# A change to a kernel

A Trainium2 kernel in raw Bass. Each change is traced through the code before it is run; then its result is given, and at the end why.

## The inputs

From the reference program:

~~~python
D_MODEL = 1024
BATCH = 1
SEQ = 1024
DEPTH = 2
N_MIXERS = 2
PLE_DIM = 256
CONV_DIM = D_MODEL
CONV_WIDTH = 31
HEAD_DIM = 64
HEADS_PER_GROUP = 8
DILATION_GROUPS = ((128, 1), (512, 4), (2048, 16))
N_GROUPS = len(DILATION_GROUPS)
QKV_DIM = N_GROUPS * HEADS_PER_GROUP * HEAD_DIM
ATTN_OUT_DIM = HEADS_PER_GROUP * HEAD_DIM
BLOCK = 128
ROPE_THETA = 500000.0
ROT_DIM = HEAD_DIM // 4
EPS = 1e-6
NEG_INF = -1e30
N_CONV_LAYERS = (DEPTH + 1) // 2
N_ATTN_LAYERS = DEPTH // 2
OUT_SCALE = (2.0 * DEPTH) ** -0.5
PLE_SCALE = 0.5
DEPTH_2 = 1
GRID_W = 64
NA_HEADS = 8
NA_HEAD_DIM = 64
NA_WIDTH = NA_HEADS * NA_HEAD_DIM
NA_ROWS = 8
NA_COLS = 16
RET_HEADS = 4
RET_QK_DIM = 64
RET_V_DIM = 2 * RET_QK_DIM
RET_QK_WIDTH = RET_HEADS * RET_QK_DIM
RET_V_WIDTH = RET_HEADS * RET_V_DIM
RET_CHUNK = 128
ROPE_BASE = 10000.0
MIX_WIDTH = NA_WIDTH + RET_V_WIDTH
IN_WIDTH = 3 * NA_WIDTH + 2 * RET_QK_WIDTH + 2 * RET_V_WIDTH
D_FF = 4 * D_MODEL
NEG = -1e30
F32 = jnp.float32
def setup_inputs(seed=0):
    out = dict(first_inputs(seed))
    for name, value in second_inputs(seed + 1).items():
        if name != "x":
            out[name + "_2"] = value
    return out
def setup_inputs(seed=0):
    import zlib
    import numpy as np
    out = dict(_drawn_inputs(seed))
    spreads = {}
    factors = {'norm_g': 8.0,
     'conv_dw_b': 6.37,
     'conv_ln_g': 8.0,
     'conv_ln_b': 8.0,
     'attn_q_norm': 8.0,
     'attn_k_norm': 8.0,
     'ple_norm_g': 64.0,
     'na_rpb_2': 200.0,
     'ret_norm_gain_2': 51.17,
     'norm_mix_2': 10.303,
     'norm_mlp_2': 51.744,
     'norm_final_2': 19.182}
    for name, (base, spread) in spreads.items():
        noise = np.random.default_rng([zlib.crc32(name.encode()), seed]).standard_normal(out[name].shape)
        drawn = base * np.exp(spread * noise) if base else spread * noise
        out[name] = __import__('jax').numpy.asarray(drawn.astype(out[name].dtype))
    for name, factor in factors.items():
        out[name] = (out[name] * factor).astype(out[name].dtype)
    return out
~~~

## The kernel

This version passes the check below. Parts that the changes do not touch are left out, as marked.

~~~python
from collections import defaultdict
from contextlib import ExitStack, contextmanager
import concourse.bass as bass
from concourse import mybir
F32 = mybir.dt.float32
F32R = mybir.dt.float32r
I32 = mybir.dt.int32
ALU = mybir.AluOpType
ACT = mybir.ActivationFunctionType
AX = mybir.AxisListType
P = 128
D = 1024
T = 1024
KT = D // P
HALF = 512
PLE_K = 2
CONV_W = 31
PAD = CONV_W - 1
HD = 64
ROT_HALF = HD // 8
PAIRS = 4
GROUPS = 3
BLOCKS = T // P
GRID_W = 64
NA_ROWS = 8
RET_HEADS = 4
# ... lines 27 to 29 left out
SCALE = HD**-0.5
# ... lines 31 to 33 left out
RPB_COLS = 2 * 16 - 1
RPB_ROW = RPB_COLS * GRID_W
RPB_HEAD = (2 * NA_ROWS - 1) * RPB_ROW
TWO_PI_PARTS = (6.28125, 0.0019350051879882812, 3.0199157663446e-07)
POOL_TAPS = 10
# ... lines 39 to 52 left out
NA_KEYS = [(0, 4, False), (0, 4, False), (0, 5, True), (1, 5, True), (2, 5, True), (3, 5, True),
           (4, 4, False), (4, 4, False)]
NA_ALL = 14
NA_INNER = 10
# ... lines 57 to 62 left out
        self.cd = 0
        self.ab = 0
    def now(self, name, back=0):
        at = self.base[name] - back
        for i, per in self.loops:
            at = i * per.get(name, 0) + at
        return at
    def next(self, name, n=1):
        self.base[name] += n
        return self.now(name)
# ... lines 73 to 83 left out
class Region:
    def __init__(self, nc, *spans):
        self.nc, self.spans = nc, [list(s) for s in spans]
    def take(self, name, shape, dt=F32):
        n = 4
        for x in shape[1:]:
            n *= x
        for span in self.spans:
            if span[1] - span[0] >= n:
                at = span[0]
                span[0] += -(-n // 32) * 32
                self.at = at
                return self.nc.alloc_sbuf_tensor_at(name, shape, dt, offset=at)
        raise ValueError(f"no room for {name}")
def build(nc, x, p, positions, vecs, dw, w, wp, rpb, decay, masks, na_masks, rot, mats, diffs, stats_dram, out):
    with ExitStack() as ctx:
# ... lines 100 to 103 left out
        S = Semaphores()
        base = -(-nc.sbuf_base // 64) * 64
        end = nc.sbuf_usable_end
        KB = 1024
# ... lines 108 to 113 left out
        HB = split_pair("HB", HB0, KT)
# ... lines 115 to 121 left out
        ones = rm.take("ones", [P, P])
# ... lines 123 to 125 left out
        eps = rm.take("eps", [P, 1])
# ... lines 127 to 132 left out
        def col(name, k=0, n=1):
            return vec[:, VEC[name] + k:VEC[name] + k + n]
        def dcol(name, k):
            return vec[:, bass.ds(k + VEC[name], 1)]
# ... lines 137 to 172 left out
        YS = split_pair("YS", HB0 + 32 * KB, PAIRS)
        rmix = Region(nc, (HA0, HB0), (free0, end))
        mix = rmix.take("mix", [P, KT, T])
        nqT, nkT, nvT = (rmix.take(n, [P, T]) for n in ("nqT", "nkT", "nvT"))
        nV = rmix.take("nV", [P, BLOCKS, P])
        na_mask = rmix.take("na_mask", [P, NA_ALL + NA_INNER, GRID_W])
        bias = [rmix.take(f"bias{h}", [P, NA_ALL + NA_INNER, GRID_W]) for h in range(2)]
        nO = rmix.take("nO", [P, BLOCKS, 2, HD])
        NK = 5 * P
        nsc = [rmix.take(f"nsc{i}", [P, NK]) for i in range(2)]
        npt = [rmix.take(f"npt{i}", [P, NK]) for i in range(2)]
# ... lines 184 to 199 stand in the diff
        OC = T - HD
        block = ctx.enter_context(nc.Block())
        UNITS = [(h, b) for h in range(2) for b in range(BLOCKS)]
        def attn_keys(g, b):
            own = (b, 1, P if g < 2 else 2 * P)
            if (g == 0 and b > 0) or (g == 1 and b % 2):
# ... lines 206 to 223 left out
        def _(sp):
            n = Tally()
            def weight_pair(t):
                for q in range(2):
                    sp.wait_ge(S[f"w_ready{q}"], n.now(f"w_ready{q}"))
# ... lines 229 to 233 left out
            sp.dma_start(ones[:, :], mats[0]).then_inc(S["ones_loaded"], 16)
# ... lines 235 to 238 left out
            sp.dma_start(ident[:, :], mats[1]).then_inc(S["ident_loaded"], 16)
            sp.dma_start(head_ones[:, :], mats[2]).then_inc(S["head_ones_loaded"], 16)
            sp.dma_start(perm[:, :], mats[3]).then_inc(S["perm_loaded"], 16)
# ... lines 242 to 249 left out
        def _(pool):
            n = Tally()
            def settle():
                pool.sem_inc(S["pool_settled"], 1)
# ... lines 254 to 309 left out
        def _(pe):
            n = Tally()
            def take_ab():
                b = n.ab
                n.ab ^= 1
                pe.wait_ge(S[f"ab_free{b}"], n.now(f"ab_free{b}"))
                n.next(f"ab_free{b}")
                return b
            def take_cd():
                b = n.cd
                n.cd ^= 1
                pe.wait_ge(S[f"cd_free{b}"], n.now(f"cd_free{b}"))
                n.next(f"cd_free{b}")
                return b
            def products(b, q, h, ks, w0=0, first=True, last=True):
                hi, lo = h
                for k in ks:
                    for step, (wt, act) in enumerate(((w_hi[q], hi), (w_hi[q], lo), (w_lo[q], hi))):
                        for c in range(2):
                            cols = slice(c * HALF, (c + 1) * HALF)
                            op = pe.matmul(AB[b][:, cols], wt[:, w0 + k, :], act[:, k, cols],
                                           start=(first and k == ks[0] and step == 0),
                                           stop=(last and k == ks[-1] and step == 2))
                return op
            def linear(q, h, pre=None):
                pe.wait_ge(S[f"w_ready{q}"], n.next(f"w_ready{q}"))
                b = take_ab()
                for k in range(KT):
                    if pre:
                        pre(k)
                    op = products(b, q, h, [k], first=(k == 0), last=(k == KT - 1))
                op.then_inc(S[f"lin_done{q}"], 1)
                return b
            def column_sums(src, m, b, first=True, last=True, ps=CD):
                for c in range(2):
                    cols = slice(c * HALF, (c + 1) * HALF)
                    op = pe.matmul(ps[b][:, cols], m[:, :], src[:, cols], start=first, stop=last)
                return op
# ... lines 348 to 403 left out
            def turn(src, count):
                b = take_cd()
                for c in range(count):
                    op = pe.transpose(CD[b][:, c * P:(c + 1) * P], src(c), ident[:, :])
                return b, op
# ... lines 409 to 447 left out
            def dilated(g, q):
# ... lines 449 to 452 left out
                for u in range(BLOCKS + 2):
# ... lines 454 to 475 left out
                    if u >= 2:
                        k0, nk, _ = attn_keys(g, u - 2)
                        pe.wait_ge(S["turned_copied"], n.next("turned_copied"))
                        for h in range(2):
                            for c in range(nk):
                                at = (h * nk + c) * P
# ... lines 482 to 495 left out
            def kv(q):
                linear_around(q ^ 1, KT // 2, lambda: head_squares("q"))
                linear_around(q, 3, lambda: head_squares("k"))
            def combine():
                pe.wait_ge(S["O_scaled"], n.next("O_scaled"))
                b = take_cd()
                for c in range(2):
# ... lines 503 to 508 left out
                    for i, (g, blk, dst, sel) in enumerate(todo):
                        op = pe.matmul(dst, O[:, g, blk, :], sel, start=(i == 0), stop=(i == len(todo) - 1),
                                       skip_group_check=True)
# ... lines 512 to 549 left out
            opening(0, HB)
            with n.loop(pe, PAIRS // 2, w_ready0=3, w_ready1=3, ab_free0=3, ab_free1=3, cd_free0=18, cd_free1=18,
                        scores_out=32, probs_ready=32, turned_copied=32, nO_scaled=2):
                def turn_out():
                    pe.wait_ge(S["nO_scaled"], n.next("nO_scaled"))
                    turn(lambda c: nO[:, c, :, :].rearrange("p h d -> p (h d)"), BLOCKS)[1] \
                        .then_inc(S["combined"], 1)
                for t in range(2):
                    linear(t ^ 1, HB)
                    if t == 1:
                        turn_out()
# ... lines 561 to 619 stand in the diff
            def down():
                def u_ready(k):
                    pe.wait_ge(S["u_ready"], n.next("u_ready"))
                linear(0, HB, pre=u_ready)
                for t in range(1, KT):
                    linear(t % 2, HB)
            opening(0, HA)
            for t in range(1, KT):
                linear(t % 2, HA)
            down()
            with n.loop(pe, FF_CHUNKS - 1, w_ready0=8, w_ready1=8, ab_free0=8, ab_free1=8, u_ready=KT):
# ... lines 631 to 635 left out
        def _(act):
            n = Tally()
            def settle():
                if n.loops:
                    act.sem_inc(S["act_settled"], 1)
            def after(name):
                act.wait_ge(S[name], n.next(name))
            def pass_ab(count=1):
                for _ in range(count):
                    n.next(f"ab_free{n.ab}")
                    n.ab ^= 1
            def after_ab():
                b = n.ab
                n.ab ^= 1
                act.wait_ge(S[f"ab_free{b}"], n.next(f"ab_free{b}"))
            def next_cd():
                b = n.cd
                n.cd ^= 1
                n.next(f"cd_free{b}")
                return b, S[f"cd_free{b}"]
            def next_ab():
                b = n.ab
                n.ab ^= 1
                n.next(f"ab_free{b}")
                return b, S[f"ab_free{b}"]
            def inverse_root(dst, b, scale, done, ps=CD, free="cd_free"):
                act.activation(dst, ps[b][:, :], ACT.Ln, scale=scale, bias=eps[:, :]).then_inc(S[f"{free}{b}"], 1)
                act.wait_ge(S[f"{free}{b}"], n.now(f"{free}{b}"))
                act.activation(dst, dst, ACT.Exp, scale=-0.5).then_inc(S[done], 1)
            def norm_stats():
                after("stats_done")
                b, _ = next_cd()
                inverse_root(rstd[:, :], b, 1.0 / D, "rstd_ready")
            def absorb(gain, hi, xs):
                settle()
                act.activation(hi, xs, ACT.Identity, scale=gain).then_inc(S["hi_ready"], 1)
# ... lines 672 to 692 left out
            def tap_products(u, c, part):
# ... lines 694 to 700 left out
                for j in range(TAP_ENDS[part], TAP_ENDS[part + 1]):
                    at = CONV_W - POOL_TAPS + j
# ... lines 703 to 705 left out
                    act.activation(tap_out[j % 2][:, :], ypad[u][:, at:at + T], ACT.Identity,
                                   scale=act_dw[:, at:at + 1]).then_inc(S["tap_product"], 1)
# ... lines 708 to 845 left out
            def roots(between=None):
                for name, src, root, dst in (("q", q_in, q_root, qT), ("k", k_in, k_root, kT)):
# ... lines 848 to 857 left out
                    b, _ = next_cd()
# ... lines 859 to 862 left out
            def pair(j, last):
# ... lines 864 to 869 left out
                for g in range(GROUPS):
# ... lines 871 to 875 left out
                    for src, dst in stats_moves(st[:, g], g, g):
                        act.dma_start(dst, src).then_inc(S["stats_stored"], 16)
# ... lines 878 to 883 left out
                act.activation(cw[:, 0, :], cw[:, 0, :], ACT.Exp).then_inc(S["share_ready"], 1)
# ... lines 885 to 888 left out
            with n.loop(act, PAIRS - 1, ab_free0=5, ab_free1=5, cd_free0=17, cd_free1=17, q_sum=3, k_sum=3,
                        q_gained=3, k_gained=3, scores_out=24,
                        v_turned=3, turned=24, unit_done=24, probs_ready=24, stats_stored=80, stats_seen=240,
# ... lines 892 to 895 left out
            act.wait_ge(S[f"cd_free{b}"], n.now(f"cd_free{b}"))
            for k in range(PAIRS):
                act.copy(YS[0][:, k, :], y_at[:, k, :]).then_inc(S["ys_hi"], 1)
# ... lines 899 to 902 left out
            def load_bias(pair):
                for h in range(2):
                    for d0, count, at in ((1, NA_ALL, 0), (3, NA_INNER, NA_ALL)):
                        for par in (1, 0):
                            row = (pair * 2 + h) * RPB_HEAD + ((d0 - par) * RPB_ROW + RPB_COLS // 2)
                            src = bass.AP(tensor=rpb.tensor, offset=row,
# ... lines 909 to 913 left out
            with n.loop(act, PAIRS // 2, ab_free0=3, ab_free1=3, cd_free0=18, cd_free1=18, scores_out=32, v_turned=2,
                        turned=32, unit_done=32, combined=2) as i:
                for t in range(2):
# ... lines 917 to 919 left out
                    pass_ab(3)
                    attention(lambda bq: NA_KEYS[bq][:2], nsc, npt, nV,
                              lambda h, bq, w: nst[:, h, w, bq:bq + 1])
                    if t == 0:
                        load_bias(pair + 1)
                    after("combined")
                    b, free = next_cd()
# ... lines 927 to 995 stand in the diff
            norm_stats()
            def up():
                for t in range(KT):
                    after_ab()
                    act.wait_ge(S["u_ready"], n.now("u_ready"))
                    n.next("u_ready")
                    act.activation(sq[:, :], ta[:, :], ACT.Square).then_inc(S["u_sq"], 1)
                    act.wait_ge(S["u_sq"], n.next("u_sq"))
                    act.copy(HB[0][:, t, :], sq[:, :]).then_inc(S["u_hi"], 1)
            with n.loop(act, FF_CHUNKS - 1, ab_free0=8, ab_free1=8, u_sq=KT, u_ready=KT):
                up()
                pass_ab(KT)
            up()
            act.wait_ge(S["u_ready"], n.now("u_ready"))
            for k in range(KT):
# ... lines 1011 to 1013 left out
                act.activation((sq, ta)[k % 2][:, :], X[:, k, :], ACT.Square).then_inc(S["sq_ready"], 1)
# ... lines 1015 to 1020 left out
        def _(dve):
            n = Tally()
            def after(name, count=1):
                dve.wait_ge(S[name], n.next(name, count))
            def next_ab():
                b = n.ab
                n.ab ^= 1
                n.next(f"ab_free{b}")
                return b, S[f"ab_free{b}"]
            def next_cd():
                b = n.cd
                n.cd ^= 1
                n.next(f"cd_free{b}")
                return b, S[f"cd_free{b}"]
            def settle():
                if n.loops:
                    dve.sem_inc(S["dve_settled"], 1)
            def step(op):
                op.then_inc(S["dve_step"], 1)
                dve.wait_ge(S["dve_step"], n.next("dve_step"))
            def absorb(gain, h, k, xs):
                after("hi_ready")
                dve.scalar_tensor_tensor(h[1][:, k, :], xs, gain, h[0][:, k, :].bitcast(F32), ALU.mult,
                                         ALU.subtract).then_inc(S["h_ready"], 1)
                after("sq_ready")
                dve.wait_ge(S["ssum_added"], n.now("ssum_added"))
# ... lines 1047 to 1064 left out
            def evacuate(dst, q, ps=None):
                after(f"lin_done{q}")
                b, free = next_ab()
                dve.tensor_tensor(dst, AB[b][:, :] if ps is None else ps(AB[b]),
                                  rstd[:, :] if ps is None else ps(rstd), ALU.mult).then_inc(free, 1)
                return b
# ... lines 1071 to 1233 left out
                dve.tensor_tensor(src[:, :], src[:, :], cosT[:, :], ALU.mult).then_inc(S["dve_step"], 1)
# ... lines 1235 to 1268 left out
            def pair(j, last):
# ... lines 1270 to 1304 left out
                dve.tensor_tensor(y_at[:, j, :], CD[b][:, :], y_at[:, j, :], ALU.mult).then_inc(free, 1)
                dve.wait_ge(free, n.now(f"cd_free{b}"))
# ... lines 1307 to 1309 left out
            with n.loop(dve, PAIRS - 1, ab_free0=5, ab_free1=5, cd_free0=17, cd_free1=17, lin_done0=5, lin_done1=5,
                        q_swapped=192, k_swapped=192, q_root_ready=3, k_root_ready=3, dve_step=34, scores_done=24,
                        turned=24, unit_done=24, stats_seen=240, share_ready=1, gate_silu=1, combined=1) as j:
                pair(j, last=False)
            pair(PAIRS - 1, last=True)
            for k in range(PAIRS):
                dve.wait_ge(S["ys_hi"], k + 1)
                dve.tensor_tensor(YS[1][:, k, :], y_at[:, k, :], YS[0][:, k, :].bitcast(F32),
                                  ALU.subtract).then_inc(S["ys_ready"], 1)
# ... lines 1319 to 1324 left out
            with n.loop(dve, PAIRS // 2, ab_free0=3, ab_free1=3, cd_free0=18, cd_free1=18, lin_done0=3, lin_done1=3,
                        bias_loaded=256, dve_step=6, scores_done=32, turned=32, unit_done=32):
                for t in range(2):
# ... lines 1328 to 1333 left out
                    def bias_of(h, bq):
                        k0, nk, inner = NA_KEYS[bq]
                        r0 = NA_ALL if inner else 2 * (k0 - bq) + 6
                        return bias[h][:, r0:r0 + 2 * nk, :].rearrange("p r c -> p (r c)")
                    attention(lambda bq: NA_KEYS[bq][:2], nsc, bias_of, lambda h, bq: nO[:, bq, h, :],
                              lambda h, bq, w: nst[:, h, w, bq:bq + 1])
                    for b in range(2):
                        dve.wait_ge(S[f"cd_free{b}"], n.now(f"cd_free{b}"))
                    step(dve.reciprocal(nst[:, :, 1, :], nst[:, :, 1, :]))
                    scale = nst[:, :, 1, :].rearrange("p h b -> p b h").unsqueeze(3)
                    dve.tensor_tensor(nO[:, :, :, :], nO[:, :, :, :], scale.to_broadcast([P, BLOCKS, 2, HD]),
                                      ALU.mult).then_inc(S["nO_scaled"], 1)
                    next_cd()
# ... lines 1347 to 1426 stand in the diff
            def up():
                for t in range(KT):
                    after(f"lin_done{t % 2}")
                    b, free = next_ab()
                    dve.scalar_tensor_tensor(ta[:, :], AB[b][:, :], 0.0, rstd[:, :], ALU.max,
                                             ALU.mult).then_inc(free, 1)
                    after("u_hi")
                    dve.tensor_tensor(HB[1][:, t, :], sq[:, :], HB[0][:, t, :].bitcast(F32),
                                      ALU.subtract).then_inc(S["u_ready"], 1)
            def down(t):
                after(f"lin_done{t % 2}")
                b, free = next_ab()
                dve.tensor_tensor(X[:, t, :], X[:, t, :], AB[b][:, :], ALU.add).then_inc(free, 1)
# ... lines 1440 to 1445 left out
            for t in range(KT + 1):
                if t < KT:
                    down(t)
                if t >= 1:
                    after("sq_ready")
                    dve.wait_ge(S["ssum_added"], n.now("ssum_added"))
                    dve.tensor_tensor(ssum[:, :], ssum[:, :], (sq, ta)[(t - 1) % 2][:, :],
                                      ALU.add).then_inc(S["ssum_added"], 1)
# ... lines 1454 to 1456 left out
            for k in DVE_OUT:
                dve.scalar_tensor_tensor(X[:, k, :], X[:, k, :], col("final", k), rstd[:, :], ALU.mult,
                                         ALU.mult).then_inc(S["out_ready"], 1)
def _tables():
# ... lines 1461 to 1467 left out
    row, c = i // GRID_W, i % GRID_W
    first = np.clip(c - 8, 0, GRID_W - 16)
    k = np.arange(GRID_W)
    seen = (k[None, :] >= first[:, None]) & (k[None, :] < first[:, None] + 16)
    rows = np.arange(-4, 6)
# ... lines 1473 to 1475 left out
    na_masks = np.where(np.concatenate([every, inner], axis=1), 0, NEG).astype(f32)
    inv = 1.0 / (f32(10000.0) ** (np.arange(0, HD, 2, dtype=f32) / f32(HD)))
    ang = (inv.astype(f32)[i % HD % (HD // 2)][:, None] * np.arange(T, dtype=f32)[None, :]).astype(f32)
    rot = np.stack([np.cos(ang.astype(np.float64)), np.sin(ang.astype(np.float64))]).astype(f32)
    def swap(half):
        m = np.zeros((P, P), f32)
        for o in range(P):
            d = o % HD
            if d < half:
                m[o + half, o] = -1.0
            elif d < 2 * half:
# ... lines 1487 to 1495 stand in the diff
    return masks, na_masks, rot, mats, diffs, inv_freq
def _layout(a):
    import numpy as np
    def tiles(m):
        kk, mm = m.shape
        return np.ascontiguousarray(m.reshape(kk // P, P, mm // P, P).transpose(2, 1, 0, 3))
    masks, na_masks, rot, mats, diffs, inv_freq = _tables()
    ci, ai, wi = tiles(a["conv_w_in"][0]), tiles(a["attn_w_in"][0]), tiles(a["w_in_2"][0])
# ... lines 1504 to 1506 left out
    ao = ao.reshape(4, 2, P, 4, P).transpose(0, 2, 1, 3, 4).reshape(4, P, KT, P)
    w = []
    for c in range(KT):
        w += [ci[c], ci[KT + c]] + ([ci[2 * KT + c - 1]] if c else [])
    w += [ci[3 * KT - 1]]
    w += list(tiles(a["conv_w_out"][0])) + list(ple[0])
    for j in range(PAIRS):
        w += [ai[k * 12 + g * 4 + j] for g in range(GROUPS) for k in range(3)] + [ai[36 + j]]
# ... lines 1515 to 1523 stand in the diff
    w = np.stack(w).reshape(N_W, P, KT * P)
    def cols(v):
        return v.reshape(-1, P).T
    vecs = np.concatenate(
        [cols(v) for v in (a["norm_g"][0], a["ple_norm_g"][0], a["norm_g"][1], a["ple_norm_g"][1], a["norm_mix_2"][0],
# ... lines 1529 to 1535 stand in the diff
        "positions": a["positions"],
        "vecs": vecs,
        "dw": a["conv_dw"][0].reshape(CONV_W, KT, P).transpose(2, 1, 0),
# ... lines 1539 to 1545 stand in the diff
def kernel(**inputs):
    import numpy as np
    from concourse import bacc
    from concourse.bass_utils import run_bass_kernel_spmd
    arrays = _layout({k: np.asarray(v) for k, v in inputs.items()})
    nc = bacc.Bacc("TRN2", target_bir_lowering=False, num_devices=1)
    args = {k: nc.dram_tensor(k + "_dram", v.shape, mybir.dt.from_np(v.dtype), kind="ExternalInput").ap()
# ... lines 1553 to 1558 left out
~~~

## The check

Each version is built for the chip and then run in the instruction-level simulator with its race detector on. The run must end, and the outputs must be finite and agree with the reference within bounds. A version can fail by a data race, a semaphore race, a deadlock, NaN or inf, wrong values, a read of memory that it has not written, or a refusal by the build. The simulator fills memory that was never written with NaN and refuses most reads of bytes that still belong to an earlier tile. The race detector takes semaphore waits and drains, with what follows from them, as order. Queue order serves between TensorE's matmuls and transposes, except in the row-tile case below; on another engine it does not order a compute instruction's write after an earlier compute instruction's read, whatever the distance. It also counts as data races, when nothing orders them, two engines on one PSUM bank and 32-partition quadrant, reads included; two matmuls from different row tiles of one tiling mode into one bank and quadrant; and two Pool instructions in which different Q7 cores both read or both write the same 16 partitions, the cores being counted from each operand's start partition. A wait on an engine's compute instruction covers its earlier compute instructions. Most reads of SBUF or PSUM bytes last written under another tensor's name are refused, padding included.

## Change 1, to the kernel above

~~~diff
--- before.py
+++ after.py
@@ -184,16 +184,32 @@
         nst = rmix.take("nst", [P, 2, 2, BLOCKS])
         rqT = nqT
         rr = Region(nc, (HA0 + 36 * KB, HB0), (free0, end))
-        rkT, rtmp, rcos, rsin = (rr.take(n, [P, T]) for n in ("rkT", "rtmp", "rcos", "rsin"))
-        rV = rr.take("rV", [P, BLOCKS, P])
-        SPAN = T + (BLOCKS - 1) * P
-        decay_t = rr.take("decay_t", [P, SPAN])
-        sd = rr.take("sd", [P, 2, T])
-        d_neg = Region(nc, (rr.at, rr.at + 8 * KB)).take("d_neg", [P, SPAN])
-        lg = rr.take("lg", [P, 2, RET_HEADS])
-        r_root, r_m1 = (rr.take(n, [P, T]) for n in ("r_root", "r_m1"))
-        def lg_col(way, head):
-            return lg[:, way, bass.ds(head, 1)]
+        rkT, qs = (rr.take(n, [P, T]) for n in ("rkT", "qs"))
+        rV = [rr.take(f"rV{h}", [P, BLOCKS, P]) for h in range(2)]
+        r_m1, KZ, sd, sd_sq = [], [], [], []
+        for h in range(2):
+            KZ.append(rr.take(f"KZ{h}", [P, BLOCKS, P]))
+            r_m1.append(Region(nc, (rr.at, rr.at + 4 * KB)).take(f"r_m1{h}", [P, T]))
+        for h in range(2):
+            sd.append(rr.take(f"sd{h}", [P, BLOCKS, P]))
+            sd_sq.append(Region(nc, (rr.at, rr.at + 4 * KB)).take(f"sd_sq{h}", [P, T]))
+        in_sd = Region(nc, (rr.at, rr.at + 4 * KB))
+        steps = in_sd.take("steps", [P, 2 * P + 2])
+        d_neg = in_sd.take("d_neg", [P, P])
+        rcos = rr.take("rcos", [P, T])
+        St = [Region(nc, (rr.at, rr.at + 4 * KB)).take("St0", [P, BLOCKS, P])]
+        rsin = rr.take("rsin", [P, T])
+        St.append(Region(nc, (rr.at, rr.at + 4 * KB)).take("St1", [P, BLOCKS, P]))
+        tab = rr.take("tab", [P, 2 * RET_HEADS * P + 3 * RET_HEADS])
+        TAB_X, TAB_Z = RET_HEADS * P, 2 * RET_HEADS * P
+        centre = rr.take("centre", [P, P])
+        lg = rr.take("lg", [P, 4, RET_HEADS])
+        def lg_col(row, head):
+            return lg[:, row, head:head + 1]
+        def by_chunk(t):
+            return t[:, :].rearrange("p (c i) -> p c i", c=BLOCKS)
+        def every_chunk(at):
+            return tab[:, at:at + P].unsqueeze(1).to_broadcast([P, BLOCKS, P])
         p_a, p_b = side("A", HA0), side("B", HB0)
         AB = [ctx.enter_context(nc.psum_tensor(f"ps_{n}", [P, T], F32)) for n in "AB"]
         CD = [ctx.enter_context(nc.psum_tensor(f"ps_{n}", [P, T], F32)) for n in "CD"]
@@ -561,59 +577,95 @@
                     linear(t, HB)
                     neighbourhood(t ^ 1)
                 turn_out()
+            def evacuated(b):
+                pe.wait_ge(S[f"ab_free{b}"], n.now(f"ab_free{b}"))
+            def chunk(t, c, rows=slice(0, P)):
+                return t[rows, c * P:(c + 1) * P]
+            def centred_turn(v):
+                b = take_cd()
+                for c in range(BLOCKS):
+                    op = pe.matmul(chunk(CD[b], c), chunk(v, c), centre[:, :], start=True, stop=True)
+                op.then_inc(S["v_turned"], 1)
+            def chunk_states(h):
+                b = take_cd()
+                for c in range(BLOCKS):
+                    op = pe.matmul(chunk(CD[b], c), KZ[h][:, c, :], rV[h][:, c, :], start=True, stop=True)
+                op.then_inc(S["kv_done"], 1)
+            def head_outs(scores_in):
+                ob = [CD[take_cd()], CD[take_cd()]]
+                evacuated(scores_in)
+                for h in range(2):
+                    for c in range(BLOCKS):
+                        pe.matmul(chunk(ob[h], c), rV[h][:, c, :], sd[h][:, c, :], start=(c % 4 == 0), stop=False,
+                                  skip_group_check=True)
+                pe.wait_ge(S["xi_ready"], n.next("xi_ready", 2))
+                pe.wait_ge(S["state_ready"], n.next("state_ready", 2))
+                fwd, bwd = slice(0, HD), slice(HD, P)
+                for q, hf, hb in ((rqT, 0, 1), (qs, 1, 0)):
+                    for c in range(BLOCKS):
+                        if c > 0:
+                            op = pe.matmul(chunk(ob[hf], c), St[hf][fwd, c, :], chunk(q, c, fwd), start=False,
+                                           stop=(hf == 1 and c % 4 == 3), skip_group_check=True)
+                        if c < BLOCKS - 1:
+                            op = pe.matmul(chunk(ob[hb], c), St[hb][bwd, c, :], chunk(q, c, bwd), start=False,
+                                           stop=(hb == 0 and c in (3, 6)), skip_group_check=True)
+                op.then_inc(S["out_done"], 1)
+            def head_vars():
+                for h in range(2):
+                    pe.wait_ge(S["r_sq_ready"], n.next("r_sq_ready"))
+                    column_sums(sd_sq[h], ones, take_cd()).then_inc(S["r_var"], 1)
+            def mix_part(b, q, ks):
+                for k in ks:
+                    pe.wait_ge(S["mix_ready"], k + 1)
+                    op = products(b, q, HB, [k], first=(k == 0), last=(k == KT - 1))
+                return op
+            pe.wait_ge(S["centre_loaded"], 16)
             for i in range(RET_HEADS // 2):
-                def evacuated(b):
-                    pe.wait_ge(S[f"ab_free{b}"], n.now(f"ab_free{b}"))
+                last = i == RET_HEADS // 2 - 1
+                v_in = [mix[:, PAIRS + 2 * i + h, :] for h in range(2)]
                 bk = linear(1, HB)
                 evacuated(bk ^ 1)
                 column_sums(rqT, perm, take_cd()).then_inc(S["rq_swapped"], 1)
+                bv = linear(0, HB)
                 evacuated(bk)
                 column_sums(rkT, perm, take_cd()).then_inc(S["rk_swapped"], 1)
-                bv = linear(0, HB)
                 linear(1, HB)
                 evacuated(bv)
-                turned, op = turn(lambda c: rtmp[:, c * P:(c + 1) * P], BLOCKS)
-                op.then_inc(S["v_turned"], 1)
-                v_copied = n.now(f"cd_free{turned}")
-                pe.wait_ge(S["rqk_ready"], n.next("rqk_ready"))
-                for h in range(2):
-                    rows = slice(HD * h, HD * h + HD)
-                    slots = []
-                    for jt in range(BLOCKS + 1):
-                        if jt < BLOCKS:
-                            b = take_ab()
-                            slots.append(b)
-                            for c in range(2):
-                                cols = slice(c * HALF, (c + 1) * HALF)
-                                op = pe.matmul(AB[b][:, cols], rkT[rows, jt * P:(jt + 1) * P], rqT[rows, cols],
-                                               start=True, stop=True)
-                            op.then_inc(S["rs_done"], 1)
-                        if jt == 1:
-                            pe.wait_ge(S[f"cd_free{turned}"], v_copied)
-                            out_b = take_cd()
-                        if jt >= 1:
-                            evacuated(slots[jt - 1])
-                            for c in range(2):
-                                cols = slice(c * HALF, (c + 1) * HALF)
-                                op = pe.matmul(CD[out_b][:, cols], rV[:, jt - 1, :], sd[:, (jt - 1) % 2, cols],
-                                               start=(jt == 1), stop=(jt == BLOCKS))
-                            op.then_inc(S["sd_used"], 1)
-                    if h == 0 or i == 0:
-                        bv = linear(0, HB)
-                    pe.wait_ge(S[f"cd_free{out_b}"], n.now(f"cd_free{out_b}"))
-                    column_sums(r_m1, ones, take_cd()).then_inc(S["r_sum"], 1)
-                    if h == 0:
-                        linear(1, HB)
-                        evacuated(bv)
-                        turned, op = turn(lambda c: rtmp[:, c * P:(c + 1) * P], BLOCKS)
-                        op.then_inc(S["v_turned"], 1)
-                        v_copied = n.now(f"cd_free{turned}")
-                    pe.wait_ge(S["r_sq_ready"], n.next("r_sq_ready"))
-                    column_sums(r_root, ones, take_cd()).then_inc(S["r_var"], 1)
-            def mix_ready(k):
-                pe.wait_ge(S["mix_ready"], k + 1)
-            linear(0, HB, pre=mix_ready)
-            linear(1, HB)
+                centred_turn(v_in[0])
+                pe.wait_ge(S["rk_ready"], n.next("rk_ready"))
+                turn(lambda c: chunk(rkT, c), BLOCKS)[1].then_inc(S["k_turned"], 1)
+                bg = linear(0, HB)
+                evacuated(bg ^ 1)
+                centred_turn(v_in[1])
+                pe.wait_ge(S["rq_ready"], n.next("rq_ready"))
+                s0 = take_ab()
+                sb = [AB[s0], CD[take_cd()]]
+                for c in range(BLOCKS):
+                    for h in range(2):
+                        rows = slice(HD * h, HD * h + HD)
+                        op = pe.matmul(chunk(sb[h], c), chunk(rkT, c, rows), chunk(rqT, c, rows), start=True, stop=True)
+                op.then_inc(S["rs_done"], 1)
+                chunk_states(0)
+                pe.wait_ge(S["w_ready1"], n.next("w_ready1"))
+                bg = take_ab()
+                op = products(bg, 1, HB, range(PAIRS), last=False)
+                if last:
+                    op.then_inc(S["h_half_used"], 1)
+                chunk_states(1)
+                products(bg, 1, HB, range(PAIRS, KT), first=False).then_inc(S["lin_done1"], 1)
+                head_outs(s0)
+                if not last:
+                    linear(0, HB)
+                    head_vars()
+            pe.wait_ge(S["w_ready0"], n.next("w_ready0"))
+            m0 = take_ab()
+            mix_part(m0, 0, range(KT - 2))
+            head_vars()
+            pe.wait_ge(S["w_ready1"], n.next("w_ready1"))
+            m1 = take_ab()
+            mix_part(m1, 1, range(KT - 2))
+            mix_part(m0, 0, range(KT - 2, KT)).then_inc(S["lin_done0"], 1)
+            mix_part(m1, 1, range(KT - 2, KT)).then_inc(S["lin_done1"], 1)
             with n.loop(pe, KT // 2 - 1, w_ready0=1, w_ready1=1, ab_free0=1, ab_free1=1):
                 for t in range(2):
                     linear(t, HB)
@@ -927,69 +979,82 @@
                     settle()
                     act.copy(mix[:, pair, :], CD[b][:, :]).then_inc(free, 1)
             act.wait_ge(free, n.now(f"cd_free{b}"))
-            act.dma_start(rcos[:, :], rot[0]).then_inc(S["rcos_loaded"], 16)
-            act.dma_start(rsin[:, :], rot[1]).then_inc(S["rsin_loaded"], 16)
             act.dma_start(lg[:, :, :], decay).then_inc(S["decay_loaded"], 16)
+            act.dma_start(steps[:, :], diffs).then_inc(S["diffs_loaded"], 16)
+            def load_rot():
+                act.dma_start(rcos[:, :], rot[0]).then_inc(S["rot_loaded"], 16)
+                act.dma_start(rsin[:, :], rot[1]).then_inc(S["rot_loaded"], 16)
+            load_rot()
+            act.dma_start(centre[:, :], mats[4]).then_inc(S["centre_loaded"], 16)
             act.wait_ge(S["decay_loaded"], 16)
             act.activation(lg[:, :, :], lg[:, :, :], ACT.Exp).then_inc(S["gamma_ready"], 1)
             act.wait_ge(S["gamma_ready"], 1)
             act.activation(lg[:, :, :], lg[:, :, :], ACT.Ln, scale=-1.0, bias=1.0).then_inc(S["gamma_ready"], 1)
-            act.wait_ge(S["gamma_ready"], 2)
+            after("decay_arg")
+            act.activation(tab[:, :], tab[:, :], ACT.Exp).then_inc(S["tab_ready"], 1)
+            act.wait_ge(S["tab_ready"], 1)
             def round_mix(ks):
                 for k in ks:
                     act.copy(HB[0][:, k, :], mix[:, k, :]).then_inc(S["mix_hi"], 1)
             for i in range(RET_HEADS // 2):
-                def load_diffs():
-                    act.dma_start(decay_t[:, :], diffs).then_inc(S["diffs_loaded"], 16)
+                last = i == RET_HEADS // 2 - 1
                 def gate(h):
-                    pass_ab()
                     after_ab()
                     g = mix[:, i * 2 + h + PAIRS, :]
-                    settle()
                     act.activation(g, g, ACT.Silu).then_inc(S["gate_silu"], 1)
-                def decay_table():
-                    after("decay_arg")
-                    act.activation(decay_t[:, :], decay_t[:, :], ACT.Exp).then_inc(S["decay_ready"], 1)
-                def values_turned():
+                def values_turned(h):
                     after("v_turned")
                     b, free = next_cd()
-                    act.copy(rV[:, :, :].rearrange("p b d -> p (b d)"), CD[b][:, :]).then_inc(free, 1)
-                def head_out():
-                    pass_ab(BLOCKS)
-                    act.wait_ge(S["sd_used"], n.next("sd_used", BLOCKS))
+                    act.copy(rV[h][:, :, :].rearrange("p c e -> p (c e)"), CD[b][:, :]).then_inc(free, 1)
+                def keys_turned():
+                    after("k_turned")
                     b, free = next_cd()
-                    act.activation(r_m1[:, :], CD[b][:, :], ACT.Identity, scale=SCALE).then_inc(free, 1)
-                def squares():
-                    b, free = next_cd()
-                    act.wait_ge(free, n.now(f"cd_free{b}"))
-                    act.activation(r_root[:, :], r_m1[:, :], ACT.Square).then_inc(S["r_sq_ready"], 1)
-                def head_root():
-                    after("r_var")
-                    b, _ = next_cd()
-                    inverse_root(r_root[:, :], b, 1.0 / P, "r_root_ready")
-                pass_ab(1 if i == 0 else 2)
+                    k = CD[b][:, :].rearrange("p (c h d) -> p c h d", c=BLOCKS, h=2)
+                    for h in range(2):
+                        for way in range(2):
+                            at = TAB_Z + way * RET_HEADS + 2 * i + h
+                            op = act.activation(KZ[h][:, :, way * HD:(way + 1) * HD], k[:, :, h, :], ACT.Identity,
+                                                scale=tab[:, at:at + 1])
+                    op.then_inc(free, 1)
+                pass_ab(3)
                 next_cd()
                 next_cd()
-                load_diffs()
+                after("rq_ready")
+                for h in range(2):
+                    act.dma_start(qs[HD * h:HD * h + HD, :], rqT[HD * (1 - h):HD * (1 - h) + HD, :]) \
+                        .then_inc(S["qs_loaded"], 16)
+                values_turned(0)
+                keys_turned()
+                values_turned(1)
                 gate(0)
-                decay_table()
-                values_turned()
-                head_out()
-                load_diffs()
-                decay_table()
-                squares()
+                pass_ab()
+                if last:
+                    act.wait_ge(S["h_half_used"], 1)
+                    round_mix(range(PAIRS))
                 gate(1)
-                values_turned()
-                head_root()
-                head_out()
-                last = i == RET_HEADS // 2 - 1
                 if last:
-                    round_mix(range(0, 2))
-                squares()
-                if last:
-                    round_mix(range(2, PAIRS))
-                head_root()
-            for k in range(PAIRS, KT):
+                    act.wait_ge(S["r_out"], 2)
+                    round_mix(range(PAIRS, KT - 2))
+                else:
+                    pass_ab()
+                for _ in range(3):
+                    next_cd()
+                after("out_done")
+                if not last:
+                    load_rot()
+                for h in range(2):
+                    b, free = next_cd()
+                    act.activation(sd_sq[h][:, :], CD[b][:, :], ACT.Square, scale=SCALE).then_inc(S["r_sq_ready"], 1)
+                    act.activation(r_m1[h][:, :], CD[b][:, :], ACT.Identity, scale=SCALE).then_inc(free, 1)
+                after("r_var")
+                after("r_var")
+                var = [next_cd() for _ in range(2)]
+                for h, (b, free) in enumerate(var):
+                    act.activation(sd_sq[h][:, :], CD[b][:, :], ACT.Ln, scale=1.0 / P, bias=eps[:, :]).then_inc(free, 1)
+                for h, (b, free) in enumerate(var):
+                    act.wait_ge(free, n.now(f"cd_free{b}"))
+                    act.activation(sd_sq[h][:, :], sd_sq[h][:, :], ACT.Exp, scale=-0.5).then_inc(S["r_root_ready"], 1)
+            for k in range(KT - 2, KT):
                 act.wait_ge(S["r_out"], k - PAIRS + 1)
                 round_mix([k])
             absorb_sum("mlp", HA)
@@ -1347,80 +1412,110 @@
                     evacuate(nqT[:, :], t ^ 1)
             for b in range(2):
                 dve.wait_ge(S[f"cd_free{b}"], n.now(f"cd_free{b}"))
-            for name in ("rcos_loaded", "rsin_loaded"):
-                dve.wait_ge(S[name], 16)
-            dve.wait_ge(S["gamma_ready"], 2)
             def mix_rest(ks):
                 for k in ks:
                     dve.wait_ge(S["mix_hi"], k + 1)
                     dve.tensor_tensor(HB[1][:, k, :], mix[:, k, :], HB[0][:, k, :].bitcast(F32),
                                       ALU.subtract).then_inc(S["mix_ready"], 1)
+            def decay_args():
+                after("gamma_ready", 2)
+                after("diffs_loaded", 16)
+                apart, toward = steps[:, 0:P], steps[:, P:2 * P]
+                for head in range(RET_HEADS):
+                    d = tab[:, head * P:(head + 1) * P]
+                    dve.tensor_scalar(d, apart, 0.0, lg_col(0, head), ALU.max, ALU.mult).then_inc(S["dve_step"], 1)
+                    n.next("dve_step")
+                    step(dve.tensor_scalar(d_neg[:, :], apart, 0.0, lg_col(1, head), ALU.min, ALU.mult))
+                    step(dve.tensor_tensor(d, d, d_neg[:, :], ALU.subtract))
+                    dve.tensor_scalar(tab[:, TAB_X + head * P:TAB_X + (head + 1) * P], toward, lg_col(3, head), None,
+                                      ALU.mult)
+                for way in range(2):
+                    at = TAB_Z + way * RET_HEADS
+                    dve.tensor_scalar(tab[:, at:at + RET_HEADS], lg[:, way, :], steps[:, 2 * P + way:2 * P + way + 1],
+                                      None, ALU.mult)
+                at = TAB_Z + 2 * RET_HEADS
+                dve.tensor_scalar(tab[:, at:at + RET_HEADS], lg[:, 2, :], float(P), None,
+                                  ALU.mult).then_inc(S["decay_arg"], 1)
             for i in range(RET_HEADS // 2):
-                if i:
-                    evacuate(rqT[:, :], 0)
-                evacuate(rkT[:, :], 1)
-                for name, t in (("rq_swapped", rqT), ("rk_swapped", rkT)):
+                last = i == RET_HEADS // 2 - 1
+                def turned_pair(name, t, other, ready):
                     after(name)
+                    if name == "rq_swapped":
+                        after("rot_loaded", 32)
                     step(dve.tensor_tensor(t[:, :], t[:, :], rcos[:, :], ALU.mult))
                     b, free = next_cd()
-                    dve.tensor_tensor(r_m1[:, :], CD[b][:, :], rsin[:, :], ALU.mult).then_inc(free, 1)
+                    dve.tensor_tensor(other[:, :], CD[b][:, :], rsin[:, :], ALU.mult).then_inc(free, 1)
                     dve.wait_ge(free, n.now(f"cd_free{b}"))
-                    op = dve.tensor_tensor(t[:, :], t[:, :], r_m1[:, :], ALU.add)
-                    if t is rqT:
-                        step(op)
-                op.then_inc(S["rqk_ready"], 1)
-                def decay_args(h):
-                    head = i * 2 + h
-                    after("diffs_loaded", 16)
-                    step(dve.tensor_scalar(d_neg[:, :], decay_t[:, :], 0.0, lg_col(1, head), ALU.min, ALU.mult))
-                    step(dve.tensor_scalar(decay_t[:, :], decay_t[:, :], 0.0, lg_col(0, head), ALU.max, ALU.mult))
-                    dve.tensor_tensor(decay_t[:, :], decay_t[:, :], d_neg[:, :], ALU.subtract) \
-                        .then_inc(S["decay_arg"], 1)
-                def less_mean():
-                    after("r_sum")
+                    dve.tensor_tensor(t[:, :], t[:, :], other[:, :], ALU.add).then_inc(S[ready], 1)
+                def states(h):
+                    after("kv_done")
                     b, free = next_cd()
-                    dve.scalar_tensor_tensor(r_m1[:, :], CD[b][:, :], -1.0 / P, r_m1[:, :], ALU.mult,
-                                             ALU.add).then_inc(free, 1)
+                    kv = by_chunk(CD[b])
+                    fwd, bwd = slice(0, HD), slice(HD, P)
+                    at = TAB_Z + 2 * RET_HEADS + 2 * i + h
+                    end_c = BLOCKS - 1
+                    for c in range(end_c):
+                        for way, src, dst in ((fwd, c, c + 1), (bwd, end_c - c, end_c - c - 1)):
+                            if c == 0:
+                                op = dve.tensor_copy(St[h][way, dst, :], kv[way, src, :])
+                            else:
+                                back = 0 if c == end_c - 1 and way == bwd else 1
+                                dve.wait_ge(S["dve_step"], n.now("dve_step", back))
+                                op = dve.scalar_tensor_tensor(St[h][way, dst, :], St[h][way, src, :],
+                                                              tab[way, at:at + 1], kv[way, src, :], ALU.mult, ALU.add)
+                            if c < end_c - 1:
+                                op.then_inc(S["dve_step"], 1)
+                                n.next("dve_step")
+                            elif way == fwd:
+                                op.then_inc(S["state_ready"], 1)
+                            else:
+                                op.then_inc(free, 1)
                 def finish(h):
                     after("r_root_ready")
-                    step(dve.tensor_tensor(r_m1[:, :], r_m1[:, :], r_root[:, :], ALU.mult))
+                    step(dve.tensor_tensor(r_m1[h][:, :], r_m1[h][:, :], sd_sq[h][:, :], ALU.mult))
                     after("gate_silu")
                     gate = mix[:, i * 2 + h + PAIRS, :]
-                    dve.scalar_tensor_tensor(gate, r_m1[:, :], dcol("ret_gain", i * 2 + h), gate, ALU.mult,
+                    dve.scalar_tensor_tensor(gate, r_m1[h][:, :], col("ret_gain", i * 2 + h), gate, ALU.mult,
                                              ALU.mult).then_inc(S["r_out"], 1)
                     dve.wait_ge(S["r_out"], n.next("r_out"))
-                def decayed(h):
-                    after("decay_ready")
-                    for jt in range(BLOCKS):
-                        after("rs_done")
-                        if jt >= 2:
-                            after("sd_used")
-                        b, free = next_ab()
-                        at = (BLOCKS - 1 - jt) * P
-                        dve.tensor_tensor(sd[:, jt % 2, :], AB[b][:, :], decay_t[:, at:at + T],
-                                          ALU.mult).then_inc(free, 1)
-                        if h == 1 and jt == 3:
-                            finish(0)
-                    after("sd_used", 2)
+                evacuate(rkT[:, :], 1)
+                if i == 0:
+                    decay_args()
+                turned_pair("rq_swapped", rqT, qs, "rq_ready")
+                evacuate(mix[:, i * 2 + PAIRS, :], 0)
+                turned_pair("rk_swapped", rkT, r_m1[0], "rk_ready")
+                evacuate(mix[:, i * 2 + 1 + PAIRS, :], 1)
+                for _ in range(3):
                     next_cd()
-                decay_args(0)
-                evacuate(rtmp[:, :], 0)
-                evacuate(mix[:, i * 2 + PAIRS, :], 1)
-                next_cd()
-                decayed(0)
-                decay_args(1)
-                evacuate(rtmp[:, :], 0)
-                less_mean()
+                evacuate(mix[:, i * 2 + PAIRS, :], 0)
+                if i == 0:
+                    after("tab_ready")
+                after("rs_done")
+                ab, ab_free = next_ab()
+                cd, cd_free = next_cd()
+                dve.tensor_tensor(sd[1][:, :, :], by_chunk(CD[cd]), every_chunk((2 * i + 1) * P),
+                                  ALU.mult).then_inc(cd_free, 1)
+                dve.tensor_tensor(sd[0][:, :, :], by_chunk(AB[ab]), every_chunk(2 * i * P),
+                                  ALU.mult).then_inc(ab_free, 1)
+                after("qs_loaded", 32)
+                for t, x_at in ((rqT, 0), (qs, P)):
+                    dve.tensor_tensor(by_chunk(t), by_chunk(t), every_chunk(TAB_X + 2 * i * P + x_at),
+                                      ALU.mult).then_inc(S["xi_ready"], 1)
+                states(0)
+                if last:
+                    mix_rest(range(PAIRS))
+                states(1)
                 evacuate(mix[:, i * 2 + 1 + PAIRS, :], 1)
-                next_cd()
-                next_cd()
-                decayed(1)
-                less_mean()
-                next_cd()
-                if i == RET_HEADS // 2 - 1:
-                    mix_rest(range(PAIRS))
-                finish(1)
-            mix_rest(range(PAIRS, KT))
+                if last:
+                    mix_rest(range(PAIRS, KT - 2))
+                for _ in range(4):
+                    next_cd()
+                if not last:
+                    after("out_done")
+                    evacuate(rqT[:, :], 0)
+                for h in range(2):
+                    finish(h)
+            mix_rest(range(KT - 2, KT))
             absorb_sum("mlp", HA)
             next_cd()
             after("rstd_ready")
@@ -1487,9 +1582,9 @@
                 m[o - half, o] = 1.0
         return m
     heads = (i[:, None] // HD == i[None, :] // HD).astype(f32)
-    mats = np.stack([np.ones((P, P), f32), np.eye(P, dtype=f32), heads, swap(HD // 2)])
-    span = T + (BLOCKS - 1) * P
-    diffs = (np.arange(span)[None, :] - (BLOCKS - 1) * P - i[:, None]).astype(f32)
+    mats = np.stack([np.ones((P, P), f32), np.eye(P, dtype=f32), heads, swap(HD // 2), np.eye(P, dtype=f32) - f32(1.0 / P)])
+    toward = np.where(i[:, None] < HD, i[None, :] + 1, P - i[None, :])
+    diffs = np.concatenate([i[None, :] - i[:, None], toward, (P - 1 - i)[:, None], i[:, None]], axis=1).astype(f32)
     rope_inv = 1.0 / (f32(500000.0) ** (np.arange(0, 16, 2, dtype=f32) / f32(16)))
     sign = np.where(i % HD < ROT_HALF, -1, 1)
     inv_freq = np.where(i % HD < 2 * ROT_HALF, sign * rope_inv.astype(f32)[i % ROT_HALF], 0).astype(f32)
@@ -1515,9 +1610,7 @@
     w += list(ao) + list(ple[1])
     w += [wi[k * 4 + j] for j in range(PAIRS) for k in range(3)]
     for j in range(2):
-        w += [wi[12 + j], wi[14 + j]]
-        for h in (2 * j, 2 * j + 1):
-            w += [wi[16 + h], wi[20 + h]]
+        w += [wi[12 + j], wi[14 + j]] + [wi[at + h] for at in (16, 20) for h in (2 * j, 2 * j + 1)]
     w += list(tiles(a["w_out_2"][0]))
     for c in range(FF_CHUNKS):
         w += list(up[c * KT:(c + 1) * KT]) + list(tiles(down[c * D:(c + 1) * D]))
@@ -1529,7 +1622,10 @@
                            a["norm_mlp_2"][0], a["norm_final_2"], a["conv_dw_b"][0], a["conv_ln_g"][0],
                            a["conv_ln_b"][0], a["ret_norm_gain_2"][0], np.tile(a["attn_q_norm"][0], 2),
                            np.tile(a["attn_k_norm"][0], 2), inv_freq)], axis=1)
-    decay = np.stack([a["ret_decay_fwd_2"][0], a["ret_decay_bwd_2"][0]])
+    fwd, bwd = (np.broadcast_to(a[f"ret_decay_{way}_2"][0], (P, RET_HEADS)) for way in ("fwd", "bwd"))
+    low = np.arange(P)[:, None] < HD
+    decay = np.stack([fwd, bwd, np.where(low, fwd, bwd),
+                      np.where(low, fwd, bwd.reshape(P, 2, 2)[:, :, ::-1].reshape(P, RET_HEADS))], axis=1)
     out = {
         "x": a["x"][0].T.reshape(KT, P, T),
         "p": a["p"][:, 0].transpose(0, 2, 1).reshape(2, PLE_K, P, T),
@@ -1539,7 +1635,7 @@
         "w": w,
         "wp": a["ple_w_proj"].reshape(2, PLE_K, P, KT, P).transpose(0, 3, 2, 1, 4),
         "rpb": np.tile(a["na_rpb_2"][0], (1, 1, GRID_W)),
-        "decay": np.broadcast_to(decay, (P, 2, RET_HEADS)),
+        "decay": decay,
         "masks": masks, "na_masks": na_masks, "rot": rot, "mats": mats, "diffs": diffs,
     }
     return {k: np.ascontiguousarray(v) for k, v in out.items()}
~~~

### Trace

1. The hunks, in order.
- Allocation: `rkT, qs, rV0/1, KZ0/1, sd0/1, rcos, rsin, tab, centre, lg`. Aliases: `r_m1` on KZ, `sd_sq` on sd, `steps`/`d_neg` on sd1, `St0/1` on rcos/rsin.
- TensorE: per-tile scores become chunked retention; `head_outs` puts inner and state products into `ob[0]`, `ob[1]` in CD.
- ScalarE: new loads, `qs` DMA, KZ scaling, squares and roots.
- VectorE: `decay_args`, `states`, one decay multiply per head.
- Tables and layout: `centre`, `toward`, `diffs`, weight order q,k,v,v,g,g, four-row `decay`.

2. Aliases: does `steps` survive until its last read? It fits: 258 floats is 1032 bytes, rounded to 1056, plus 512 for `d_neg`, inside 4 KiB. VectorE reads it in `decay_args`; `sd[1]` is written after `after("tab_ready")`, which follows `decay_arg` on the last of those instructions. `St0` over `rcos`: `step` waits on the rcos product and `dve.wait_ge(free, ...)` on the rsin product before `states`. `load_rot()` for i=1 follows `after("out_done")`, after TensorE's St reads. Closed.

3. Weight slots: k1, v0 0, v1 1, g0 0, g1 1, next q 0. The layout gives wi 12+j, 14+j, 16+h twice, 20+h twice, which matches `linear(1), linear(0), linear(1), linear(0)`, then slot 1 and slot 0.

4. CD parity per trip, calling the first c0: rq c0, rk c1, v0 c0, k c1, v1 c0, scores c1, kv0 c0, kv1 c1, ob c0 and c1, variances c0 and c1. That is 12. VectorE steps 2+3+1+2+4 = 12; ScalarE 2+3+3+2+2 = 12. All three stay even. AB: k, v0, v1, g0, scores, g1, with q on a non-last trip; ScalarE's `pass_ab(3)`, gate, pass, gate, pass agrees.

5. Does gate evacuation overwrite values still being turned? g0 goes into v0's mix slot after `lin_done0`, issued after `centred_turn(v_in[0])`; VectorE's wait covers TensorE's earlier matmuls. g1 follows `centred_turn(v_in[1])` likewise. No fault.

6. `states`, c=0: copies kv0 to St 1 (fwd) and kv7 to St 6 (bwd), two `dve_step` increments. c=1 fwd waits with back 1, hence on the c=0 fwd; bwd waits with back 1 after the fwd increment, hence on the c=0 bwd. At c=6 the fwd increments `state_ready`, so bwd uses back 0 and waits on bwd c=5. Does TensorE miss the last bwd write, which increments only `free`? `head_outs` begins with two `take_cd()`; these wait for c0 and c1 freed by exactly those writes. Slots fwd 0 and bwd 7 are unwritten, and `if c > 0` and `if c < BLOCKS - 1` never read them.

7. The algebra. KZ carries gamma^(127-j) and gamma^j; `toward` is i+1 and P-i; distances are 128+i-j and 128+j-i, correct. Row 3 swaps bwd within head pairs, so rqT's high half gets head 2i+1 and qs's high half head 2i. Centring v makes the group mean zero, so only the variance is needed.

8. `qs`: DMA starts after `rq_ready`; VectorE scales rqT in place only after `rs_done` and `qs_loaded` 32. At i=1 qs is scratch again, after VectorE's `out_done`. Closed.

9. Last trip, deadlock? VectorE's `mix_rest(range(PAIRS))` needs ScalarE's rounding, which needs `h_half_used`; that needs g1's bank, freed by g0's evacuation earlier on VectorE. `chunk_states(1)` comes after the half. HB halves are rounded after their readers: k 0..3 after `h_half_used`, 4 and 5 after g1's evacuation. No cycle.

10. Row tiles in scores: `rows` is 0:64 for h=0 and 64:128 for h=1, two row tiles. Targets are `AB[s0]` and a CD tensor, so different banks. Closed.

11. Row tiles in `head_outs`. The inner products `rV[h]`, `sd[h]` use all 128 rows, another tiling mode. Then `for q, hf, hb in ((rqT, 0, 1), (qs, 1, 0))`: fwd is rows 0:64, bwd is rows 64:128. With rqT: c=1 fwd writes `ob[0]` columns 128:256, bank 0, from row tile 0; c=0..2 bwd write `ob[1]` from row tile 64. Neighbouring instructions go to different tensors. With qs: c=0 bwd writes `ob[0]` columns 0:128, bank 0, from row tile 64; c=1 bwd writes columns 128:256, the very columns row tile 0 accumulated into. Outputs span 128 partitions, so every quadrant is shared.

12. Is there a wait between the passes? The last are `xi_ready` and `state_ready`, before both; the only increment is `out_done` after both. No full-array matmul and no semaphore falls between. rqT ends at c=7 fwd into `ob[0]` bank 1; qs later writes `ob[0]` bank 1 at c=4..6 bwd. The Trainium skill's PSUM page states that different row tiles may not access one bank at the same time and leaves the synchronising to software; the check refuses queue order across row tiles of one tiling mode in one bank and quadrant. The two-pass arrangement only adds distance. `ob[1]` has the mirrored pair.

13. Later places: `sd_sq` and `r_m1` are written after `out_done`; root reads follow `r_var`. `mix_part` keeps m0 and m1 in separate AB tensors, and `mix_ready` reaches 6 before `finish`. No further fault.

14. Values, counts and lifetimes hold. The one access left unordered is step 11's: row tiles 0 and 64 accumulate into the same CD banks in `head_outs`, on every schedule. The forecast is a data race in PSUM.

Verdict before the run: it fails with a data race (chance of passing: 27 in 100).

### Result

The version failed with a data race.

~~~text
PsumBankConflict: PSUM bank conflict (core 0): PE WRITE(ps_D) and the earlier PE WRITE(ps_D) both use PSUM bank 6, partitions 0-31, and nothing orders them: the earlier instruction is PE instruction #7292 and engine PE is only synchronized with PE instructions through #7246. PSUM collision: two Tensor Engine matmuls from different row tiles (stationary operands at SBUF partitions 0 and 64, tiling mode 64x128) write the same PSUM bank quadrant (partitions 0-127 and 0-127) without ordering. The PE array runs different row tiles of one tiling mode concurrently; on trn2 this is NRT error 1004 (PSUM_COLLISION) at 4 or more fp32 columns per matmul and silently wrong sums at 1-2 columns.
Prior Instruction I-5410 :  PE Matmult out=[dt.float32@ps_D_set+384:[[1024, 128], [1, 128]]] in=[dt.float32@nqT_109_set+384:[[1024, 64], [1, 128]], dt.float32@St0_137_set+384:[[1024, 64], [1, 128]]] start_tensor_calc=False stop_tensor_calc=False tile_size=(64, 128) tile_position=(0, 0) 
Current Instruction I-5419 :  PE Matmult out=[dt.float32@ps_D_set:[[1024, 128], [1, 128]]] in=[dt.float32@qs_123_set+65536:[[1024, 64], [1, 128]], dt.float32@St0_137_set+65536:[[1024, 64], [1, 128]]] start_tensor_calc=False stop_tensor_calc=False tile_size=(64, 128) tile_position=(64, 0) 
~~~

## Trying a fix

Steps 11 and 12 found this fault. The message's I-5410 is the rqT pass at c=3, row tile 0; I-5419 is the qs pass at c=0, row tile 64. Both write bank 6 of ps_D. A completion wait between the passes must order them.

~~~diff
--- before.py
+++ after.py
@@ -610,4 +610,7 @@
                             op = pe.matmul(chunk(ob[hb], c), St[hb][bwd, c, :], chunk(q, c, bwd), start=False,
                                            stop=(hb == 0 and c in (3, 6)), skip_group_check=True)
+                    if hf == 0:
+                        op.then_inc(S["q_pass_done"], 1)
+                        pe.wait_ge(S["q_pass_done"], n.next("q_pass_done"))
                 op.then_inc(S["out_done"], 1)
             def head_vars():
~~~

The first pass ends with the forward product at c=7. Waiting for it covers every earlier matmul, so both mirrored pairs in ob[0] and ob[1] become ordered; within a pass the row tiles use different tensors. TensorE waits only for its own issued work, so no cycle arises, and the count rises by one per trip. The accumulation bits are untouched. The risks are one more semaphore and a later fault that this race hid. Chance of passing: 84 in 100.

The patched version passed the check.

The run confirms the cause and shows no second fault. The patched version was not run on a chip. The patch cures the fault: it gives real completion order in both `ob` tensors. It gives up only the overlap of the first `qs` matmuls with the end of the `rqT` pass. No other printed place needs the same wait, since the score products of the two row tiles write different tensors.

## Why change 1 failed

Queue order does not serve between matmuls of different row tiles of one tiling mode in one bank and quadrant; that rule comes from the check's text and the message. Before the change, the heads' 64-row score products were separated by the `ab_free` waits of `take_ab()`, and the accumulation in `CD[out_b]` used all 128 rows.

The chip hazard is documented: error 1004 at 4 or more columns, and these matmuls write 128. Whether two matmuls with eight between them ever overlap there is not run.

The trace in hindsight. The forecast was right. Step 11 decided it and step 12 showed that no wait intervenes.

Step 13's "`sd_sq` and `r_m1` are written after `out_done`" is false for `r_m1[0]`. VectorE also writes it much earlier, as the scratch of `turned_pair("rk_swapped", rkT, r_m1[0], "rk_ready")`. That write is harmless, since `KZ0` is filled only after `k_turned`, which follows `rk_ready`.

The counts of 12 CD slots per trip hold. The pass of the patched version, in the simulator, settles the doubts on deadlock, aliasing and values in steps 2 to 9.

To carry over. When matmuls from different row tiles of one tiling mode write one PSUM bank and quadrant, whether or not they accumulate, list the row tile of every matmul per bank and quadrant and look for a wait or a drain that covers the earlier matmul wherever the row tile changes; the eight 64-row matmuls in between did not count as order for the check here.
